# A change to a kernel

A Trainium2 kernel in Tile for eight cores. Each change is traced through the code before it is run; then its result is given, and at the end why.

## The inputs

From the reference program:

~~~python
D_MODEL = 1024
BATCH = 1
SEQ = 512
DEPTH = 2
CTX_LEN = 256
GRID_W = 64
HEAD_DIM = 64
FOURIER_W = 256
FOURIER_GROUPS = 4
ATTN_HEADS = 6
ATTN_KV_HEADS = 2
ATTN_GROUP = ATTN_HEADS // ATTN_KV_HEADS
ATTN_W = ATTN_HEADS * HEAD_DIM
KV_W = ATTN_KV_HEADS * HEAD_DIM
RWKV_HEADS = 6
RWKV_W = RWKV_HEADS * HEAD_DIM
MIX_W = FOURIER_W + ATTN_W + RWKV_W
WINDOW = 128
BLOCK = 128
ROPE_BASE = 10000.0
DECAY_LORA = 64
ICLR_LORA = 64
GATE_LORA = 128
CONV_W = 3
FFN_DIM = 2752
N_MOD = 9
NORM_EPS = 1e-6
GN_EPS = 64e-5
IN_WIDTHS = (FOURIER_W, ATTN_W, KV_W, KV_W, RWKV_W, RWKV_W, RWKV_W, DECAY_LORA, DECAY_LORA, ICLR_LORA, ICLR_LORA, GATE_LORA)
IN_W = FOURIER_W + ATTN_W + 2 * KV_W + 3 * RWKV_W + 2 * DECAY_LORA + 2 * ICLR_LORA + GATE_LORA
kernel_name = 'hybrid_fourier_swa_rwkv7_prefix_dit'
_drawn_inputs = setup_float32
def setup_float32(seed: int = 0) -> dict:
    key = jax.random.key(0)
    ks = jax.random.split(key, 32)
    L, D, F = DEPTH, D_MODEL, FFN_DIM
    f32 = jnp.float32
    def nrm(i, shape, scale):
        return jax.random.normal(ks[i], shape, f32) * scale
    return {
        'x': nrm(0, (BATCH, SEQ, D), 1.0),
        'c': nrm(1, (BATCH, D), 1.0),
        'ctx': nrm(2, (BATCH, CTX_LEN, D), 1.0),
        'c_ctx': nrm(3, (D,), 1.0),
        'mod_w': nrm(4, (L, D, N_MOD * D), 0.5 * D ** -0.5),
        'mod_b': nrm(5, (L, N_MOD * D), 0.02),
        'norm_g': 1.0 + nrm(6, (L, 6, D), 0.05),
        'ffn1_wi': nrm(7, (L, D, 2 * F), D ** -0.5),
        'ffn1_wo': nrm(8, (L, F, D), F ** -0.5),
        'mix_w_in': nrm(9, (L, D, IN_W), D ** -0.5),
        'mix_w_out': nrm(10, (L, MIX_W, D), MIX_W ** -0.5),
        'attn_sink': nrm(11, (L, ATTN_HEADS), 0.5),
        'rwkv_conv': nrm(12, (L, CONV_W, 3 * RWKV_W), 0.2).at[:, CONV_W // 2].add(1.0),
        'rwkv_w0': jax.random.uniform(ks[13], (L, 2, RWKV_W), f32, -6.0, 1.0),
        'rwkv_w2': nrm(14, (L, 2, DECAY_LORA, RWKV_W), 0.1),
        'rwkv_a0': nrm(15, (L, 2, RWKV_W), 0.5),
        'rwkv_a2': nrm(16, (L, 2, ICLR_LORA, RWKV_W), 0.5 * ICLR_LORA ** -0.5),
        'rwkv_g2': nrm(17, (L, GATE_LORA, RWKV_W), GATE_LORA ** -0.5),
        'rwkv_k_k': 0.85 + nrm(18, (L, RWKV_W), 0.05),
        'rwkv_k_a': 1.0 + nrm(19, (L, RWKV_W), 0.05),
        'rwkv_r_k': nrm(20, (L, RWKV_HEADS, HEAD_DIM), 0.1),
        'rwkv_ln_g': 1.0 + nrm(21, (L, RWKV_W), 0.05),
        'rwkv_ln_b': nrm(22, (L, RWKV_W), 0.02),
        'ffn2_wi': nrm(23, (L, D, 2 * F), D ** -0.5),
        'ffn2_wo': nrm(24, (L, F, D), F ** -0.5),
    }
def setup_float32(seed=0):
    import zlib
    import numpy as np
    out = dict(_drawn_inputs(seed))
    spreads = {}
    factors = {'attn_sink': 64.0,
     'rwkv_w2': 4.426,
     'rwkv_k_k': 15.117,
     'rwkv_k_a': 3.852,
     'rwkv_ln_g': 13.609,
     'rwkv_ln_b': 33.991}
    for name, (base, spread) in spreads.items():
        noise = np.random.default_rng([zlib.crc32(name.encode()), seed]).standard_normal(out[name].shape)
        drawn = base * np.exp(spread * noise) if base else spread * noise
        out[name] = jnp.asarray(drawn.astype(out[name].dtype))
    for name, factor in factors.items():
        out[name] = (out[name] * factor).astype(out[name].dtype)
    return out
def setup_inputs():
    return {k: jnp.asarray(v).astype(jnp.bfloat16) for k, v in setup_float32(0).items()}
~~~

## The kernel

This version passes the check below. Parts that the changes do not touch are left out, as marked.

~~~python
import numpy as np
import ml_dtypes
import concourse.bass as bass
from concourse import mybir
from concourse.kernels.custom_comms import mesh
F32 = mybir.dt.float32
BF = mybir.dt.bfloat16
ALU = mybir.AluOpType
ACT = mybir.ActivationFunctionType
AX = mybir.AxisListType
G8 = [list(range(8))]
AXES = ("core_a", "core_b", "hbm")
# ... lines 13 to 18 left out
O_F, O_Q, O_K, O_V, O_R, O_LW, O_LA, O_G = 0, 256, 640, 768, 896, 2048, 2176, 2304
# ... lines 20 to 31 left out
def _consts():
# ... lines 33 to 36 left out
    same = blk[:, None] == blk[None, :]
    lt = s[:, None] < s[None, :]
    le = s[:, None] <= s[None, :]
    st = [same & lt, same & lt.T]
# ... lines 41 to 54 left out
    i2 = np.concatenate([np.eye(64), np.eye(64)], 0).astype(np.float32)
# ... lines 56 to 66 left out
    rope = np.zeros((8, 128, 2, 2, 96), np.float32)
# ... lines 68 to 83 left out
        for R in range(8):
# ... lines 85 to 92 left out
        for R in range(8):
# ... lines 94 to 117 left out
PER_CORE = ("rope", "amask", "dft", "oh")
# ... lines 119 to 122 left out
class _Kern:
    def __init__(self, tc, ins, outs):
        self.tc, self.nc, self.ins, self.outs = tc, tc.nc, ins, outs
        self.flip = 0
    def ps(self, shape, dt=F32, tag="ps"):
        return self.psum.tile(shape, dt, name=tag, tag=tag, bufs={"ps": 5, "at": 2, "atp": 1}[tag])
    def after(self, dma, inst):
        if inst is not None:
            self.tc.add_manual_dep(dma.ins, inst.ins.name, mybir.DependencyInfo(mybir.DependencyClass.Sync, mybir.DependencyReason.DATA), reason="pace")
        return dma
    def load(self, out, in_):
        d = self.nc.sync.dma_start(out=out, in_=in_)
        self.after(d, self.gate)
        return d
    def feed(self, inst, n=1):
        self.gate = inst
# ... lines 139 to 144 left out
        mesh.tile_mesh_alltoall_device(self.tc, out, in_, replica_groups=G8, stream=stream)
    def copy(self, out, in_):
        self.flip ^= 1
        if self.flip:
            self.nc.scalar.copy(out, in_)
        else:
            self.nc.vector.tensor_copy(out, in_)
    def acopy(self, out, in_):
        self.nc.scalar.copy(out, in_)
    def vcopy(self, out, in_):
        self.nc.vector.tensor_copy(out, in_)
    def tt(self, out, a, b, op, eng=None):
        (eng or self.nc.vector).tensor_tensor(out=out, in0=a, in1=b, op=op)
    def stt(self, out, a, s, b, op0, op1):
        self.nc.vector.scalar_tensor_tensor(out=out, in0=a, scalar=s, in1=b, op0=op0, op1=op1)
    def mm(self, out, lhsT, rhs, start=True, stop=True):
        return self.nc.tensor.matmul(out, lhsT, rhs, start=start, stop=stop)
# ... lines 162 to 164 left out
        nc.scalar.activation(tmp, x, ACT.Exp, scale=-1.0)
        nc.scalar.activation(tmp, tmp, ACT.Ln, bias=self.b_one[0:n])
        nc.scalar.activation(out, tmp, ACT.Exp, scale=-1.0)
    def run(self):
        tc, nc, ins = self.tc, self.nc, self.ins
        self.gate = None
# ... lines 171 to 173 left out
        with tc.sbuf_pool(name="cst", bufs=1) as cst, tc.sbuf_pool(name="wts", bufs=2) as wts, \
# ... lines 175 to 178 left out
            with tc.sbuf_pool(name="ffnA", bufs=1, reuse_waits="tile") as p:
                self.rounds([self.ffn_in(0, 0, c, p) for c in range(3)])
                rest = self.ffn(0, 0, p, [], lambda c: self.chain(self.ffn_post(0, 0, c), self.mix_in(0, c)))
                self.drain(rest)
            self.mixer(0)
            with tc.sbuf_pool(name="ffnB", bufs=1, reuse_waits="tile") as p:
# ... lines 185 to 187 left out
                self.drain(rest)
            self.mixer(1)
            with tc.sbuf_pool(name="ffnC", bufs=1, reuse_waits="tile") as p:
                self.rounds([self.chain(self.mix_post(1, c), self.ffn_in(1, 1, c, p)) for c in range(2)])
                rest = self.ffn(1, 1, p, [], lambda c: self.chain(self.ffn_post(1, 1, c), self.final(c, p)))
                self.drain(rest)
# ... lines 194 to 198 left out
    def step(g):
        if g is not None:
            next(g, None)
    @staticmethod
    def drain(gens):
        for g in gens:
            for _ in g:
                pass
    @staticmethod
    def rounds(gens):
        live = list(gens)
# ... lines 210 to 218 left out
    def setup(self):
        tc, nc, ins, cst = self.tc, self.nc, self.ins, self.cst
# ... lines 221 to 224 left out
        C = {}
# ... lines 226 to 241 left out
        def ld(k):
# ... lines 243 to 246 left out
            src = h[bass.ds(pid, 1)].squeeze(0) if k in PER_CORE else h[:]
            self.load(t[:], src)
            C[k] = t
        self.C = C
        ld("ident")
        self.ident = C["ident"]
# ... lines 253 to 262 left out
        e0 = cst.tile([128, 96], BF, name="e0")
        nc.vector.memset(e0[:], 0.0)
        nc.vector.memset(e0[0:1, :], 1.0)
        self.e0 = e0
        self.RhT = cst.tile([128, 12, 96], BF, name="RhT")
        nc.gpsimd.memset(self.RhT[:], 0.0)
        self.xs = [cst.tile([128, 8, 32], F32, name="x%d" % c) for c in range(3)]
        pt = self.ps([128, 8, 96], BF)
        for k in range(8):
            nc.tensor.transpose(pt[:, k, :], xt[:, k * 128:(k + 1) * 128], self.ident[0:96, 0:96])
        for c in range(3):
            self.copy(self.xs[c][:], pt[:, :, 32 * c:32 * c + 32])
        pr = self.ps([128, 2, 128], BF)
        for i in range(2):
            nc.tensor.transpose(pr[:, i, :], rows[:, i, :], self.ident[:])
        rT = cst.tile([128, 2, 128], F32, name="rT")
# ... lines 279 to 283 left out
        th = cst.tile([128, 16], F32, name="cth")
        self.sigmoid(th[:], cT, th[:])
        scT = self.scT = cst.tile([128, 8, 2], BF, name="scT")
        self.tt(scT[:].rearrange("p k c -> p c k"), th[:].rearrange("p (c k) -> p c k", c=2), cT.rearrange("p (c k) -> p c k", c=2), ALU.mult)
        self.modA = cst.tile([128, L, 3, 8, 2], F32, name="modA")
        self.modB = cst.tile([128, L, 3, 8, 2], F32, name="modB")
        self.modC = cst.tile([128, L, 3, 8, 2], F32, name="modC")
        self.arT = cst.tile([128, 2, 6, 192], BF, name="arT")
        nc.gpsimd.memset(self.arT[:], 0.0)
        self.qzl = cst.tile([128, 3, 2, 64], BF, name="qzl")
        nc.gpsimd.memset(self.qzl[:], 0.0)
        self.qzc = cst.tile([128, 2, 3, 32], BF, name="qzc")
        nc.gpsimd.memset(self.qzc[:], 0.0)
        self.mbs = cst.tile([128, 8, 2, 128], BF, name="mbs")
        nc.gpsimd.memset(self.mbs[:], 0.0)
        self.lw2 = cst.tile([128, 2, 384], BF, name="lw2")
# ... lines 300 to 307 stand in the diff
        self.feed(self.msend, 3)
        self.gate = None
        mpc.__exit__(None, None, None)
        self.ld, self.arrs = ld, arrs
    def mods(self, l, mw, stream):
        nc, ins, mp = self.nc, self.ins, self.nrm
        for kk in range(4):
            self.load(mw[:, kk * 2:kk * 2 + 2, :], ins["mod_w"][l].rearrange("(k p) f -> p k f", p=128)[:, kk * 2:kk * 2 + 2, :])
        yield
        pm = self.ps([128, 9, 2])
        for k in range(8):
            if k == 4:
                yield
            for t in range(9):
                nc.tensor.matmul(pm[:, t, :], mw[:, k, t * 128:(t + 1) * 128], self.scT[:, k, :], start=k == 0 and t == 0, stop=k == 7, skip_group_check=True)
        msend = mp.tile([128, 18], F32, name="msend")
        self.msend = nc.vector.tensor_tensor(out=msend[:].rearrange("p (t c) -> p t c", c=2), in0=pm[:],
                                             in1=self.mbT[:, l, :].unsqueeze(2).to_broadcast([128, 9, 2]), op=ALU.add)
        mall = mp.tile([128, 8, 18], F32, name="mall")
        self.gather(mall[:], msend[:], stream)
        mv = mall[:].rearrange("p r f -> p (r f)").rearrange("p (i k c) -> p i k c", i=9, k=8)
        for j in range(3):
            gp = self.gT[:, l, 2 * j, :].unsqueeze(2).to_broadcast([128, 8, 2])
            gq = self.gT[:, l, 2 * j + 1, :].unsqueeze(2).to_broadcast([128, 8, 2])
            self.stt(self.modA[:, l, j], mv[:, 3 * j + 1], 1.0, gp, ALU.add, ALU.mult)
            nc.vector.tensor_copy(self.modB[:, l, j], mv[:, 3 * j])
            self.stt(self.modC[:, l, j], mv[:, 3 * j + 2], 0.5 if j != 1 else 1.0, gq, ALU.mult, ALU.mult)
    def rstd_of(self, c, pieces):
# ... lines 336 to 339 left out
        yield
        ms = self.ps([128, 32])
        for k in range(8):
            self.mm(ms[:], self.ones[:], sq[:, k, :], k == 0, k == 7)
# ... lines 344 to 372 left out
    def load_ffn(self, l, which):
        nc, ins, pid = self.nc, self.ins, self.pid
# ... lines 375 to 394 left out
    def ffn(self, l, which, p, pend, make_tail):
        tc, nc, ins = self.tc, self.nc, self.ins
# ... lines 397 to 400 left out
        def F(c, ft):
# ... lines 402 to 405 left out
            pg = self.ps([128, 2, 256])
# ... lines 407 to 411 left out
            tg = p.tile([128, 256], F32, name="tg", bufs=3)
# ... lines 413 to 420 left out
                po = self.ps([128, 2, 8, 32], tag="at")
# ... lines 422 to 431 left out
        st = self.step
# ... lines 433 to 440 left out
        with tc.manual_schedule(engines={mybir.EngineType.PE}):
            if pend:
                g1, g2 = pend
                FF(0, 0); st(g1); FF(0, 1); st(g1); FF(0, 2); st(g2)
                W(0, (0, 1)); st(g2); W(0, (2, 3)); FF(1, 0); st(g2); FF(1, 1); FF(1, 2)
                self.drain(pend)
# ... lines 447 to 450 left out
            if n == 3:
                FF(2, 0)
                st(t[0]); W(1, (0, 1)); st(t[0]); W(1, (2, 3)); FF(2, 1); st(t[0]); FF(2, 2)
                st(t[1]); W(2, (0, 1)); st(t[1]); W(2, (2, 3))
                self.feed(first[-1], 2 if (l, which) == (0, 1) else 99)
                self.drain(t[0:1])
            else:
                st(t[0]); W(1, (0, 1)); st(t[0]); W(1, (2, 3)); st(t[0])
                self.drain(t[0:1])
        return t[1:]
    def ffn_post(self, l, which, c):
        po = self.ps([128, 8, 32])
        recv = self.recvs[l, which, c]
        for r in range(8):
            self.mm(po[:].rearrange("p k t -> p (k t)"), self.ident[:], recv[:, r, :], r == 0, r == 7)
        yield from self.postnorm(l, 2 * which, c, [(0, po[:])])
    def load_mix(self, l):
        src = self.ins["mix_w_in"][l].rearrange("(k p) f -> p k f", p=128)
        def w(k):
            if k == 0:
                self.w_in = self.wmix.tile([128, 8, IN_W], BF, name="w_in", offset=0)
            self.load(self.w_in[:, k], src[:, k])
        return [lambda k=k: w(k) for k in range(8)] + [lambda: self.load_mix_small(l)]
    def load_mix_small(self, l):
        nc, ins = self.nc, self.ins
# ... lines 476 to 483 stand in the diff
        for i, k in enumerate(("rwkv_k_k", "rwkv_k_a", "rwkv_r_k", "rwkv_ln_g", "rwkv_ln_b")):
            a = ins[k][l:l + 1]
            if k == "rwkv_r_k":
                a = a.rearrange("o h d -> o (h d)")
            self.load(pr[:, i, :], a.to_broadcast([96, 384]))
        sk = self.wmix.tile([128, 6], BF, name="sink", offset=59904)
        self.load(sk[:], ins["attn_sink"][l:l + 1].to_broadcast([128, 6]))
# ... lines 491 to 496 left out
        self.g2, self.prow, self.sink = g2, pr, skf
        diag = self.wmix.tile([128, 27, 128], BF, name="diag", offset=38912)
        self.after(nc.gpsimd.tensor_tensor(out=diag[:], in0=self.ident[:].unsqueeze(1).to_broadcast([128, 27, 128]),
                                           in1=self.convT[:, l, :].unsqueeze(2).to_broadcast([128, 27, 128]), op=ALU.mult), self.gate)
        self.diag = diag
    def load_wout(self, l):
        wo = self.wmix.tile([128, 8, D], BF, name="w_out", offset=38912)
        src = self.ins["mix_w_out"][l].rearrange("(k p) f -> p k f", p=128)
        for kk in range(2):
            self.load(wo[:, 4 * kk:4 * kk + 4], src[:, 4 * kk:4 * kk + 4])
        self.w_out = wo
    def mixer(self, l):
        tc, nc, C = self.tc, self.nc, self.C
        ident = self.ident
        w = self.w_in
        with tc.sbuf_pool(name="mix%d" % l, bufs=1) as p:
            h = self.hm
            def proj(ps_ap, cols):
                for k in range(8):
                    self.mm(ps_ap, cols(k), h[:, k, 0:96], k == 0, k == 7)
            mixT = p.tile([128, 8, 96], BF, name="mixT")
            with tc.manual_schedule(engines={mybir.EngineType.PE, mybir.EngineType.DVE, mybir.EngineType.Activation, mybir.EngineType.Pool}):
                self.mix_pre(p, l, proj)
                self.rwkv_a(p, l, mixT)
# ... lines 521 to 526 stand in the diff
                self.out_proj(mixT, range(0, 5), (0,), n)
                if l == 0:
                    mods = self.mods(1, self.wmix.tile([128, 8, 1152], BF, name="mw1", offset=9216), "mods1")
                    self.step(mods)
                self.rwkv_ya()
                self.out_proj(mixT, range(0, 5), (1,), n)
                if l == 0:
                    self.step(mods)
                self.rwkv_c(p, l, mixT)
                self.out_proj(mixT, range(5, 8), (0, 1), n)
                if l == 0:
                    self.drain([mods])
    def out_proj(self, mixT, fts, halves, n):
        for i in halves:
            for d4 in range(4):
                dt = 4 * i + d4
                for ft in fts:
                    self.nc.tensor.matmul(self.halves[i][:, d4, 0:n], self.w_out[:, ft, dt * 128:(dt + 1) * 128], mixT[:, ft, 0:n],
                                          start=ft == 0 and d4 == 0, stop=ft == 7, skip_group_check=True)
    def fourier1(self, p, pz, ft):
        for R in range(8):
            self.mm(pz[:, ft, :], self.fvall[:, R, ft * 128:(ft + 1) * 128], self.C["dft"][:, R, :], R == 0, R == 7)
    def fourier2(self, p, pz, mixT):
        nc, C = self.nc, self.C
        cz = p.tile([128, 2, 192], BF, name="cz")
        nc.scalar.copy(cz[:], pz[:])
        py = self.ps([128, 2, 96], tag="at")
        for ft in range(2):
            self.mm(py[:, ft, :], C["cd"][:, 0, :], cz[:, ft, 0:96], True, False)
            self.mm(py[:, ft, :], C["cd"][:, 1, :], cz[:, ft, 96:192], False, True)
        nc.scalar.copy(mixT[:, 0:2, :], py[:])
    def attention(self, p, l, kall, fvall, mixT):
        nc, C = self.nc, self.C
        ident = self.ident
# ... lines 561 to 570 left out
        def S(j):
            s = p.tile([128, 768], F32, name="asc", tag="t%d" % (1 + j % 2))
            mx = p.tile([128, 2], F32, name="amx", bufs=2)
            for i in range(2):
                ps = self.ps([128, 384], tag="at")
                self.mm(ps[:], self.qzl[:, j].rearrange("p e t -> p (e t)"), kall[:, 4 * i:4 * i + 4, :].rearrange("p r t -> p (r t)"))
                nc.vector.tensor_tensor_reduce(out=s[:, i * 384:(i + 1) * 384], in0=ps[:], in1=am[:, 4 * i:4 * i + 4, :].rearrange("p r t -> p (r t)"),
                                               scale=1.0, scalar=self.sink[:, j:j + 1] if i == 0 else mx[:, 0:1], op0=ALU.add, op1=ALU.max,
# ... lines 579 to 598 left out
            ps = self.ps([96, 256], tag="at")
# ... lines 600 to 630 left out
        for a, j, hs, fs in ((0, 0, slice(0, 2), slice(0, 64)), (0, 2, slice(2, 3), slice(64, 128)),
                             (64, 0, slice(0, 1), slice(0, 64)), (64, 1, slice(1, 3), slice(64, 128))):
            k = hs.stop - hs.start
            self.tt(o[a:a + 64, hs, :], pol[a:a + 64, hs, fs], rd[a:a + 64, hs].unsqueeze(2).to_broadcast([64, k, 64]), ALU.mult)
        if l == 0:
            oc = p.tile([96, 2, 64], BF, name="aoc")
            self.tt(oc[:], poc, rd[0:96, 3:5].unsqueeze(2).to_broadcast([96, 2, 64]), ALU.mult)
        yield
        pt = self.ps([128, 3, 96], BF)
        for e in range(2):
            es_ = slice(64 * e, 64 * e + 64)
            for j in range(3):
                nc.tensor.transpose(pt[es_, j, 0:64], o[es_, j, :], ident[es_, es_])
        nc.scalar.copy(mixT[:, 2:5, 0:64], pt[:, :, 0:64])
        if l == 0:
            pt2 = self.ps([128, 2, 3, 32], BF)
            for e in range(2):
                for g in range(2):
                    nc.tensor.transpose(pt2[64 * e:64 * e + 64, g].rearrange("p t c -> p (t c)"), oc[:, g, :], ident[0:96, 0:96])
            for e in range(2):
                es_ = slice(64 * e, 64 * e + 64)
                self.vcopy(mixT[es_, 2:5, 64:96], pt2[es_].rearrange("p g t c -> p (g t) c")[:, e::2])
    def mix_pre(self, p, l, proj):
        nc, C = self.nc, self.C
        w, h, pr, cum = self.w_in, self.hm, self.prow, C["cum"]
        ident = self.ident
        id96 = ident[0:96, 0:96]
        zs = [slice(0, 384), slice(384, 768)]
        def v2(t):
            return t.rearrange("p (z c) -> p z c", z=2)
        def bz(t):
            return t.unsqueeze(1).to_broadcast([96, 2, 384])
        def h6(t):
            return t.rearrange("p (h d) -> p h d", h=6)
        bnd = p.tile([128, 8, 4], BF, name="bnd")
        nc.vector.tensor_copy(bnd[:, :, 0:2], h[:, :, 0:64:63])
        nc.vector.tensor_copy(bnd[:, :, 2:4], h[:, :, 64:96:31])
        ball = p.tile([128, 8, 32], BF, name="ball")
        self.gather(ball[:], bnd[:].rearrange("p k b -> p (k b)"), "halo")
# ... lines 670 to 695 stand in the diff
            for c in range(2):
# ... lines 697 to 702 stand in the diff
        zp = p.tile([128, 9, 100], BF, name="zp")
        rkv = self.rkv = p.tile([96, 3, 384], BF, name="rkv")
        r, k, v = rkv[:, 0, :], rkv[:, 1, :], rkv[:, 2, :]
        def project(g):
            pz = self.ps([128, 3, 100])
            for t in range(3):
                for kk in range(8):
                    self.mm(pz[:, t, :], w[:, kk, O_R + (3 * g + t) * 128:O_R + (3 * g + t + 1) * 128], h[:, kk, :], kk == 0, kk == 7)
            gs = slice(3 * g, 3 * g + 3)
            nc.vector.tensor_copy(zp[:, gs, 0:66:65], pz[:, :, 96:98])
# ... lines 713 to 727 stand in the diff
            for t, sc in dst:
                nc.scalar.activation(t[:, zs[z]], pc[:], ACT.Exp, scale=sc)
        arT = self.arT
        bT = p.tile([128, 6, 96], BF, name="bT")
        kTt = p.tile([128, 6, 96], BF, name="kTt")
        def featmaj(src, dst):
            pt = self.ps([128, 6, 96], BF)
            for j in range(6):
                nc.tensor.transpose(pt[:, j, :], src[:, j * 128:(j + 1) * 128], id96)
            if isinstance(dst, int):
                nc.scalar.copy(arT[0:64, 0, :, dst * 96:dst * 96 + 96], pt[0:64])
                nc.vector.tensor_copy(arT[64:128, 1, :, dst * 96:dst * 96 + 96], pt[64:128])
            else:
                nc.scalar.copy(dst[:], pt[:])
        Pin, Pinv, Pex, Pend = [p.tile([96, 768], BF, name=n) for n in ("Pin", "Pinv", "Pex", "Pend")]
        project(1)
        for z in range(2):
            cumul(z, z, (Pinv, -1.0), (Pin, 1.0))
        na = p.tile([96, 768], BF, name="na", tag="b")
        m1 = p.tile([96, 768], BF, name="m1", tag="kd")
        nc.vector.tensor_scalar(out=na[:], in0=at_[:], scalar1=-0.5, scalar2=-0.5, op0=ALU.mult, op1=ALU.add)
        nc.vector.tensor_scalar(out=m1[:], in0=at_[:], scalar1=0.5, scalar2=-0.5, op0=ALU.mult, op1=ALU.add)
        self.tt(v2(m1[:]), v2(m1[:]), bz(pr[:, 1, :]), ALU.mult)
        project(0)
        conv(1)
        naP = p.tile([96, 768], BF, name="naP")
        naE = p.tile([96, 768], BF, name="naE")
        at, rt, bt, kt = [p.tile([96, 768], BF, name=n) for n in ("at", "rt", "bt", "kt")]
        nc.vector.tensor_scalar(out=m1[:], in0=m1[:], scalar1=1.0, scalar2=None, op0=ALU.add)
        self.tt(naP[:], na[:], Pinv[:], ALU.mult)
# ... lines 758 to 761 left out
        for z in range(2):
            cumul(2 + z, z, (Pex, 1.0))
        self.tt(Pinv[:], m1[:], Pinv[:], ALU.mult)
        ss = p.tile([96, 6], F32, name="kkss")
        nc.vector.tensor_reduce(out=ss[:], in_=h6(sq[:]), axis=AX.X, op=ALU.add)
        nc.vector.tensor_scalar(out=ss[:], in0=ss[:], scalar1=1e-24, scalar2=None, op0=ALU.max)
        rn = p.tile([96, 6], F32, name="kkrn")
        nc.gpsimd.tensor_tensor(out=rn[:], in0=ss[:], in1=self.nhalf[0:96, 0:1].to_broadcast([96, 6]), op=ALU.pow)
        project(2)
        self.tt(v2(kt[:]), bz(k), v2(Pinv[:]), ALU.mult)
        conv(0)
        self.tt(v2(rt[:]), bz(r), v2(Pin[:]), ALU.mult)
        kkn = p.tile([96, 384], BF, name="kkn")
        self.stt(h6(kkn[:]), h6(kkr[:]), -1.0, rn[:].unsqueeze(2).to_broadcast([96, 6, 64]), ALU.mult, ALU.mult)
        self.tt(v2(at[:]), bz(kkn[:]), v2(Pex[:]), ALU.mult)
        self.tt(v2(bt[:]), bz(kkn[:]), v2(naP[:]), ALU.mult)
        pq = self.ps([128, 4, 96])
        for t in range(3):
            proj(pq[:, t, :], lambda k, t=t: w[:, k, O_Q + t * 128:O_Q + (t + 1) * 128])
# ... lines 781 to 817 stand in the diff
        ident = self.ident
        id96 = ident[0:96, 0:96]
        pr = self.prow
        at, rt, bT, kTt, kkn, na, naE, m1, Pend, qr, t2, gate, conv, lw = self.pre
        arT = self.arT
        rkv = self.rkv
        k = rkv[:, 1, :]
        def v2(t):
            return t.rearrange("p (z c) -> p z c", z=2)
        def bz(t):
            return t.unsqueeze(1).to_broadcast([96, 2, 384])
        mE = Pend
        S = self.wmix.tile([96, 12, 4, 96], BF, name="S", offset=0)
        mk, lev = C["mask"], C["lev"]
        def score(qi, j):
            z = j // 3
            pc = self.ps([96, 2, 2, 96])
            self.mm(pc[:].rearrange("p e q t -> p e (q t)"), (bT, kTt)[qi][:, j, :], arT[:, :, j, :])
            self.tt(S[:, 2 * j:2 * j + 2, 2 * qi, :], pc[:, :, 0, :], mk[:, z:z + 1, 0:96].to_broadcast([96, 2, 96]), ALU.mult)
            nc.scalar.copy(S[:, 2 * j:2 * j + 2, 2 * qi + 1, :], pc[:, :, 1, :])
        def xt(nm, o):
            return self.wmix.tile([96, 12, 96], BF, name=nm, tag=nm, offset=o, bufs=2)
        def levmul(out, i, eng, zz=(0, 1)):
            for z in zz:
                us = slice(6 * z, 6 * z + 6)
                eng.tensor_tensor(out=out[:, us, :], in0=S[:, us, 0, :], in1=lev[:, i, z:z + 1, :].to_broadcast([96, 6, 96]), op=ALU.mult)
        def qmask(q):
            for z in range(2):
                us = slice(6 * z, 6 * z + 6)
                nc.gpsimd.tensor_tensor(out=S[:, us, q, :], in0=S[:, us, q, :], in1=mk[:, z:z + 1, 96:192].to_broadcast([96, 6, 96]), op=ALU.mult)
        for j in range(6):
            score(0, j)
        XT, X = xt("XT", 18432), xt("X", 23040)
        for g in range(2):
            us = slice(6 * g, 6 * g + 6)
            levmul(XT, 0, nc.vector, (g,))
# ... lines 854 to 866 stand in the diff
        PT = p.tile([128, 768], F32, name="PT", tag="t1")
        Dg = p.tile([128, 12, 64], F32, name="Dg")
        LV = p.tile([96, 12, 64], BF, name="LV", tag="Pin")
        bend = kend = None
        self.dec = (naE, na, m1, Pend, gate, Dg)
        lo, hi = slice(0, 64), slice(64, 128)
        ql, qc = self.qzl, self.qzc
        for i in range(1, 6):
            last = i == 5
            Gp = xt("Gp", 13824)
            XTn = xt("XT", 18432)
            Xn = None if last else xt("X", 23040)
            for g in range(3):
                us = slice(4 * g, 4 * g + 4)
                pc = self.ps([96, 4, 96])
                for u in range(4):
# ... lines 883 to 888 stand in the diff
                us = slice(4 * g, 4 * g + 4)
                if not last:
                    pa = self.ps([96, 4, 96])
                    for u in range(4):
                        self.mm(pa[:, u, :], XT[:, 4 * g + u, :], Gp[:, 4 * g + u, :])
                    self.acopy(Xn[:, us, :], pa[:])
                pb = self.ps([96, 4, 96])
                for u in range(4):
                    self.mm(pb[:, u, :], Gp[:, 4 * g + u, :], XT[:, 4 * g + u, :])
                if g == 1:
                    self.vcopy(XTn[:, us, :], pb[:])
                else:
                    self.acopy(XTn[:, us, :], pb[:])
            X, XT = Xn, XTn
            if i == 1:
# ... lines 904 to 919 stand in the diff
                    nc.scalar.activation(PT[:, z * 384:(z + 1) * 384], pc[:], ACT.Exp)
# ... lines 921 to 926 stand in the diff
                        self.mm(pc[:, u, :], S[:, 6 * g + u, 2, :], v[:, u * 64:u * 64 + 64])
                    self.copy(LV[:, 6 * g:6 * g + 6, :], pc[:])
                for dl, dc, a, ts in ((ql[lo, 0:2, 0], qc[lo, 0, 0:3:2], lo, slice(0, 2)), (ql[lo, 0:1, 1], qc[lo, 0, 1:2], hi, slice(0, 1)),
                                      (ql[hi, 1:3, 1], qc[hi, 1, 0:3:2], hi, slice(1, 3)), (ql[hi, 2:3, 0], qc[hi, 1, 1:2], lo, slice(2, 3))):
                    self.tt(dl, qr[a, ts, 0:64], t2[a, ts, 0:64], ALU.add)
                    if l == 0:
                        self.tt(dc, qr[a, ts, 64:96], t2[a, ts, 64:96], ALU.add, nc.gpsimd)
                pz = self.ps([128, 2, 192], tag="at")
                self.fourier1(p, pz, 0)
            elif i == 4:
                bend = p.tile([96, 768], BF, name="bend", tag="b")
                kend = p.tile([96, 768], BF, name="kend", tag="kd")
                self.fourier1(p, pz, 1)
                self.tt(v2(bend[:]), bz(kkn[:]), v2(naE[:]), ALU.mult)
                self.tt(v2(kend[:]), bz(k), v2(mE[:]), ALU.mult)
# ... lines 942 to 950 stand in the diff
        v = self.vc
        Dg = self.dec[5]
        WU = self.wmix.tile([96, 12, 2, 64], BF, name="WU", offset=27648)
        for g in range(3):
            pc = self.ps([96, 4, 2, 64])
            for uu in range(4):
# ... lines 957 to 974 stand in the diff
            nc.scalar.copy(mbs[:, 3 * g:3 * g + 3, z, 64:128], pcs[zg][:, :, 1, :])
        mbr = self.wmix.tile([128, 8, 256], BF, name="mbr", offset=30720)
        self.a2a(mbr[:], mbs[:].rearrange("p s z f -> p s (z f)"), "mb")
        self.rw = (S, WU, rt, mbr)
    def rwkv_b(self, p, l, att):
        tc, nc, C = self.tc, self.nc, self.C
        ident = self.ident
        S, WU, rt, mbr = self.rw
# ... lines 983 to 985 left out
        def rh(g):
            pc = self.ps([128, 4, 96])
            for uu in range(4):
                u = 4 * g + uu
                us = slice(u * 64, u * 64 + 64)
                for o, ts in ((slice(0, 64), slice(0, 64)), (slice(64, 128), slice(64, 96))):
                    self.mm(pc[o, uu, ts], WU[:, u, 0, :], S[:, u, 1, ts], True, False)
                    self.mm(pc[o, uu, ts], rt[:, us], ident[0:96, ts], False, True)
            nc.scalar.copy(RhT[0:64, 4 * g:4 * g + 4, 0:64], pc[0:64, :, 0:64])
            nc.scalar.copy(RhT[64:128, 4 * g:4 * g + 4, 64:96], pc[64:128, :, 64:96])
        def yl(hds):
            if 0 in hds:
                self.ya = self.ps([96, 384])
            for hd in hds:
                hs = slice(hd * 64, hd * 64 + 64)
                for z in range(2):
                    u = 6 * z + hd
                    nc.tensor.matmul(self.ya[:, hs], S[:, u, 1, :], WU[:, u, 1, :], start=hd == 0 and z == 0, stop=False, skip_group_check=True)
                    nc.tensor.matmul(self.ya[:, hs], S[:, u, 3, :], v[:, hs], start=False, stop=False, skip_group_check=True)
        self.step(att)
        self.step(att)
        rh(0)
        self.step(att)
        self.step(att)
# ... lines 1010 to 1012 left out
        A = lambda: self.step(att)
# ... lines 1014 to 1018 left out
        Zs = self.wmix.tile([128, 8, 2, 64], BF, name="Zs", offset=34816)
        nc.gpsimd.memset(Zs[64:128, 0, 0, :], 0.0)
        nc.gpsimd.memset(Zs[64:128, 7, 1, :], 0.0)
        mv = mbr[:].rearrange("p r (z f) -> p r z f", z=2)
        for i in range(15):
            ctx = i < 8
            ii = i % 8
            src = slice(64, 128) if ctx else slice(0, 64)
            dst = slice(64, 128) if i < 7 else slice(0, 64)
            for z in range(2):
# ... lines 1029 to 1037 stand in the diff
                f()
        Zr = self.Zr = self.wmix.tile([128, 8, 128], BF, name="Zr", offset=36864)
        self.a2a(Zr[:], Zs[:].rearrange("p r z f -> p r (z f)"), "mb")
        self.drain([att])
    def bonus(self, p):
        nc = self.nc
        pr = self.prow
        gate = self.dec[4]
        rkv = self.rkv
        r, k, v = rkv[:, 0, :], rkv[:, 1, :], rkv[:, 2, :]
# ... lines 1048 to 1052 left out
        self.tt(lg[:], pr[:, 3, :], gate[:], ALU.mult, eng)
        self.ro = (rk, lg)
    def bonus2(self, p):
        nc, pr, gate, v = self.nc, self.prow, self.dec[4], self.rkv[:, 2, :]
        rk, lg = self.ro
        eng = nc.gpsimd
        rs = p.tile([96, 6], F32, name="rks")
        nc.vector.tensor_reduce(out=rs[:], in_=rk[:].rearrange("p (h d) -> p h d", h=6), axis=AX.X, op=ALU.add)
        bg = p.tile([96, 384], F32, name="bg", tag="qr")
        self.tt(bg[:].rearrange("p (h d) -> p h d", h=6), v.rearrange("p (h d) -> p h d", h=6), rs[:].unsqueeze(2).to_broadcast([96, 6, 64]), ALU.mult, eng)
        self.tt(bg[:], bg[:], pr[:, 4, :], ALU.add, eng)
        self.tt(bg[:], bg[:], gate[:], ALU.mult, eng)
        self.ro = (lg, bg)
    def rwkv_ya(self):
        for hd in range(6):
            hs = slice(hd * 64, hd * 64 + 64)
            for z in range(2):
                u = 6 * z + hd
                self.nc.tensor.matmul(self.ya[:, hs], self.RhT[:, u, :], self.Zr[:, hd, z * 64:z * 64 + 64], start=False, stop=z == 1, skip_group_check=True)
    def rwkv_c(self, p, l, mixT):
        nc = self.nc
        lg, bg = self.ro
        ya = self.ya
# ... lines 1076 to 1085 stand in the diff
        o = p.tile([96, 384], BF, name="yo")
        self.tt(o[:], y[:].rearrange("p h d -> p (h d)"), bg[:], ALU.add)
        pt = self.ps([128, 3, 96], BF)
        for t in range(3):
            nc.tensor.transpose(pt[:, t, :], o[:, t * 128:(t + 1) * 128], id96)
        nc.scalar.copy(mixT[:, 5:8, :], pt[:])
    def final(self, c, p):
# ... lines 1093 to 1096 left out
        for k in range(8):
            nc.tensor.transpose(pt[:, k, :], xb[:, k, :], self.ident[:])
        xo = p.tile([32, 1024], BF, name="xo%d" % c)
        nc.scalar.copy(xo[:], pt[:].rearrange("p k f -> p (k f)"))
# ... lines 1101 to 1103 left out
        yield
~~~

## The check

Each version is built for the chip and then run in the instruction-level simulator with its race detector on. The run must end, and the outputs must be finite and agree with the reference within bounds. A version can fail by a data race, a semaphore race, a deadlock, NaN or inf, wrong values, a read of memory that it has not written, or a refusal by the build. The simulator fills memory that was never written with NaN and refuses most reads of bytes that still belong to an earlier tile. Tile gives a tile its slot at its first write; tiles of one tag take their slots in the order in which the code first writes them, while other ready work may be reordered; a deadlock over slots is found when the kernel is built.

## Change 1, to the kernel above

~~~diff
--- before.py
+++ after.py
@@ -300,8 +300,12 @@
         nc.gpsimd.memset(self.lw2[:], 0.0)
         self.la2 = cst.tile([128, 2, 384], BF, name="la2")
         nc.gpsimd.memset(self.la2[:], 0.0)
-        self.lb = cst.tile([128, 2, 768], BF, name="lb")
-        nc.gpsimd.memset(self.lb[:], 0.0)
+        self.lwi = cst.tile([128, 2, 96], BF, name="lwi")
+        self.lai = cst.tile([128, 2, 96], BF, name="lai")
+        for t in (self.lwi, self.lai):
+            nc.gpsimd.memset(t[:], 0.0)
+            nc.gpsimd.memset(t[64:65, 0, :], 1.0)
+            nc.gpsimd.memset(t[0:1, 1, :], 1.0)
         self.lq += self.load_ffn(0, 0)
         self.drain([self.mods(0, mp.tile([128, 8, 1152], BF, name="mw0"), "mods0")])
         self.feed(None, 2)
@@ -476,8 +480,8 @@
         for z in range(2):
             self.load(self.lw2[64 * z:64 * z + 64, z, :], ins["rwkv_w2"][l, z])
             self.load(self.la2[64 * z:64 * z + 64, z, :], ins["rwkv_a2"][l, z])
-        self.load(self.lb[0:1, 0, :], ins["rwkv_w0"][l:l + 1].rearrange("o z c -> o (z c)"))
-        self.load(self.lb[0:1, 1, :], ins["rwkv_a0"][l:l + 1].rearrange("o z c -> o (z c)"))
+            self.load(self.lw2[64 - 64 * z:65 - 64 * z, z, :], ins["rwkv_w0"][l:l + 1, z])
+            self.load(self.la2[64 - 64 * z:65 - 64 * z, z, :], ins["rwkv_a0"][l:l + 1, z])
         g2 = self.wmix.tile([128, 384], BF, name="g2", offset=55296)
         self.load(g2[:], ins["rwkv_g2"][l])
         pr = self.wmix.tile([96, 5, 384], BF, name="prow", offset=56064)
@@ -521,6 +525,7 @@
             kall, fvall = self.kall, self.fvall
             with tc.manual_schedule(engines={mybir.EngineType.PE, mybir.EngineType.DVE, mybir.EngineType.Activation}):
                 self.rwkv_wu(p)
+                self.fourier2(p, self.pz, mixT)
                 self.rwkv_b(p, l, self.attention(p, l, kall, fvall, mixT))
                 self.halves = [self.ps([128, 4, 96], tag="at") for i in range(2)]
                 n = 96 if l == 0 else 64
@@ -670,26 +675,15 @@
         pl = self.ps([128, 3, 96])
         for i, o in enumerate((O_LW, O_LA, O_G)):
             proj(pl[:, i, :], lambda k, o=o: w[:, k, o:o + 128])
-        lw_in = p.tile([128, 96], BF, name="lw_in")
-        nc.scalar.activation(lw_in[:], pl[:, 0, :], ACT.Tanh)
-        la_in = p.tile([128, 96], BF, name="la_in")
-        nc.scalar.copy(la_in[:], pl[:, 1, :])
+        lwi, lai = self.lwi, self.lai
+        for z in range(2):
+            hs = slice(64 * z, 64 * z + 64)
+            nc.scalar.activation(lwi[hs, z, :], pl[hs, 0, :], ACT.Tanh)
+        for z in range(2):
+            hs = slice(64 * z, 64 * z + 64)
+            nc.vector.tensor_copy(lai[hs, z, :], pl[hs, 1, :])
         tg = p.tile([128, 96], F32, name="lg_t")
         nc.scalar.activation(tg[:], pl[:, 2, :], ACT.Tanh, scale=0.5)
-        lg_in = p.tile([128, 96], BF, name="lg_in")
-        nc.vector.tensor_scalar(out=lg_in[:], in0=tg[:], scalar1=0.5, scalar2=0.5, op0=ALU.mult, op1=ALU.add)
-        wt = p.tile([96, 768], F32, name="wt", tag="t1")
-        at_ = p.tile([96, 768], BF, name="at_")
-        for src, wgt, j, dst in ((lw_in, self.lw2, 0, wt), (la_in, self.la2, 1, at_)):
-            for z in range(2):
-                px = self.ps([96, 384])
-                self.mm(px[:], src[:], wgt[:, z, :], True, False)
-                self.mm(px[:], self.e0[:], self.lb[:, j, z * 384:(z + 1) * 384], False, True)
-                nc.scalar.activation(dst[:, zs[z]], px[:], ACT.Tanh, scale=0.5)
-        pg = self.ps([96, 384])
-        self.mm(pg[:], lg_in[:], self.g2[:])
-        gate = p.tile([96, 384], BF, name="gate")
-        nc.scalar.copy(gate[:], pg[:])
         bv = ball[:].rearrange("p r (k c e) -> p c e k r", k=8, c=2)
         for e in range(2):
             tmp = p.tile([128, 2, 8, 8], F32, name="halo%d" % e)
@@ -697,6 +691,19 @@
                 self.tt(tmp[:, c], bv[:, c, 1 - e], C["oh"][:, e:e + 1, :].to_broadcast([128, 8, 8]), ALU.mult)
             with nc.allow_low_precision("one-hot selection is exact"):
                 nc.vector.tensor_reduce(out=h[:, :, 96 + e:100:2].rearrange("p k c -> p c k"), in_=tmp[:], axis=AX.X, op=ALU.add)
+        lg_in = p.tile([128, 96], BF, name="lg_in")
+        nc.vector.tensor_scalar(out=lg_in[:], in0=tg[:], scalar1=0.5, scalar2=0.5, op0=ALU.mult, op1=ALU.add)
+        wt = p.tile([96, 768], F32, name="wt", tag="t1")
+        at_ = p.tile([96, 768], BF, name="at_")
+        for src, wgt, dst in ((lwi, self.lw2, wt), (lai, self.la2, at_)):
+            for z in range(2):
+                px = self.ps([96, 384])
+                self.mm(px[:], src[:, z, :], wgt[:, z, :])
+                nc.scalar.activation(dst[:, zs[z]], px[:], ACT.Tanh, scale=0.5)
+        pg = self.ps([96, 384])
+        self.mm(pg[:], lg_in[:], self.g2[:])
+        gate = p.tile([96, 384], BF, name="gate")
+        nc.scalar.copy(gate[:], pg[:])
         lw = p.tile([96, 768], BF, name="lw", tag="t2")
         cst = -0.5 * float(np.exp(-0.5))
         nc.vector.tensor_scalar(out=lw[:], in0=wt[:], scalar1=1.0, scalar2=cst, op0=ALU.add, op1=ALU.mult)
@@ -713,15 +720,19 @@
             nc.scalar.copy(zp[:, gs, 1:65], pz[:, :, 0:64])
             nc.vector.tensor_copy(zp[:, gs, 66:100:33], pz[:, :, 98:100])
             nc.vector.tensor_copy(zp[:, gs, 67:99], pz[:, :, 64:96])
-        def conv(q):
-            pc = self.ps([96, 384])
-            for t3 in range(3):
+        cps = {}
+        def conv(q, t3s=range(3)):
+            if 0 in t3s:
+                cps[q] = self.ps([96, 384])
+            pc = cps[q]
+            for t3 in t3s:
                 t = q * 3 + t3
                 for j in range(3):
                     self.gate = self.mm(pc[0:64, t3 * 128:(t3 + 1) * 128], zp[:, t, j:j + 64], self.diag[:, j * 9 + t, :], j == 0, j == 2)
                 for j in range(3):
                     self.mm(pc[64:96, t3 * 128:(t3 + 1) * 128], zp[:, t, 66 + j:66 + j + 32], self.diag[:, j * 9 + t, :], j == 0, j == 2)
-            nc.scalar.copy(rkv[:, q, :], pc[:])
+            if 2 in t3s:
+                nc.scalar.copy(rkv[:, q, :], pc[:])
         def cumul(i, z, *dst):
             pc = self.ps([96, 384])
             self.mm(pc[:], cum[:, i, :], lw[:, zs[z]])
@@ -781,37 +792,40 @@
         proj(pq[:, 3, :], lambda k: w[:, k, O_K:O_K + 128])
         qs = p.tile([128, 4, 96], BF, name="qs")
         featmaj(kt, kTt)
-        nc.scalar.copy(qs[:], pq[:])
-        for z in range(2):
-            cumul(3 - z, z, (Pend, 1.0))
         featmaj(rt, 1)
         featmaj(at, 0)
         featmaj(bt, bT)
-        pf = self.ps([96, 384])
-        for (o, a, n) in ((0, O_F, 256), (256, O_V, 128)):
-            for kk in range(8):
-                self.mm(pf[:, o:o + n], h[:, kk, 0:96], w[:, kk, a:a + n], kk == 0, kk == 7)
-        pp = self.ps([128, 4, 96])
-        self.mm(pp[:].rearrange("p t q -> p (t q)"), C["perm"][:], qs[:].rearrange("p t q -> p (t q)"))
-        fvs = p.tile([96, 384], BF, name="fvs")
-        nc.scalar.copy(fvs[:], pf[:])
+        nc.scalar.copy(qs[:], pq[:])
         qr = p.tile([128, 4, 96], F32, name="qr")
         t2 = p.tile([128, 4, 96], F32, name="qr2")
         rope = C["rope"]
         nc.gpsimd.tensor_tensor(out=qr[:, 3:4], in0=qs[:, 3:4], in1=rope[:, 0, 1:2, :], op=ALU.mult)
-        self.tt(t2[:, 3:4], pp[:, 3:4], rope[:, 1, 1:2, :], ALU.mult)
-        kT = p.tile([128, 96], BF, name="kTs")
-        self.tt(kT[:], qr[:, 3], t2[:, 3], ALU.add)
-        self.tt(t2[:, 0:3], pp[:, 0:3], rope[:, 1, 0:1, :].to_broadcast([128, 3, 96]), ALU.mult)
-        kall = self.kall = p.tile([128, 8, 96], BF, name="kall")
-        fvall = self.fvall = p.tile([96, 8, 384], BF, name="fvall")
-        with self.tc.collective(replica_groups=G8, shared_outs=[kall[:], fvall[:]], sems=2, stream="kv") as cc:
-            s2, s3 = cc.sems
-            i2 = cc.remote_dma_broadcast_einops(kall[:], kT[:], remote_sem=s2, repeat="R p f -> S p R f")
-            i3 = cc.remote_dma_broadcast_einops(fvall[:], fvs[:], remote_sem=s3, repeat="R p f -> S p R f")
-            cc.wait_inc(s2, i2, acquire=[kall[:]])
-            cc.wait_inc(s3, i3, acquire=[fvall[:]])
-        nc.gpsimd.tensor_tensor(out=qr[:, 0:3], in0=qs[:, 0:3], in1=rope[:, 0, 0:1, :].to_broadcast([128, 3, 96]), op=ALU.mult)
+        def mid():
+            pf = self.ps([96, 384])
+            for (o, a, n) in ((0, O_F, 256), (256, O_V, 128)):
+                for kk in range(8):
+                    self.mm(pf[:, o:o + n], h[:, kk, 0:96], w[:, kk, a:a + n], kk == 0, kk == 7)
+            pp = self.ps([128, 4, 96])
+            self.mm(pp[:].rearrange("p t q -> p (t q)"), C["perm"][:], qs[:].rearrange("p t q -> p (t q)"))
+            fvs = p.tile([96, 384], BF, name="fvs")
+            nc.scalar.copy(fvs[:], pf[:])
+            for z in range(2):
+                cumul(3 - z, z, (Pend, 1.0))
+            yield
+            self.tt(t2[:, 3:4], pp[:, 3:4], rope[:, 1, 1:2, :], ALU.mult)
+            kT = p.tile([128, 96], BF, name="kTs")
+            self.tt(kT[:], qr[:, 3], t2[:, 3], ALU.add)
+            self.tt(t2[:, 0:3], pp[:, 0:3], rope[:, 1, 0:1, :].to_broadcast([128, 3, 96]), ALU.mult)
+            kall = self.kall = p.tile([128, 8, 96], BF, name="kall")
+            fvall = self.fvall = p.tile([96, 8, 384], BF, name="fvall")
+            with self.tc.collective(replica_groups=G8, shared_outs=[kall[:], fvall[:]], sems=2, stream="kv") as cc:
+                s2, s3 = cc.sems
+                i2 = cc.remote_dma_broadcast_einops(kall[:], kT[:], remote_sem=s2, repeat="R p f -> S p R f")
+                i3 = cc.remote_dma_broadcast_einops(fvall[:], fvs[:], remote_sem=s3, repeat="R p f -> S p R f")
+                cc.wait_inc(s2, i2, acquire=[kall[:]])
+                cc.wait_inc(s3, i3, acquire=[fvall[:]])
+            nc.gpsimd.tensor_tensor(out=qr[:, 0:3], in0=qs[:, 0:3], in1=rope[:, 0, 0:1, :].to_broadcast([128, 3, 96]), op=ALU.mult)
+        self.mid = mid()
         self.pre = (at, rt, bT, kTt, kkn, na, naE, m1, Pend, qr, t2, gate, conv, lw)
     def rwkv_a(self, p, l, mixT):
         tc, nc, C = self.tc, self.nc, self.C
@@ -854,13 +868,14 @@
             self.tt(XT[:, us], XT[:, us], id96.unsqueeze(1).to_broadcast([96, 6, 96]), ALU.add)
         LTs = [xt("LT", 9216), xt("LT", 9216)] + [p.tile([96, 12, 96], BF, name="LT%d" % i) for i in (3, 4)] + [None]
         levmul(LTs[0], 1, nc.vector)
+        self.step(self.mid)
         for g in range(2):
             pt = self.ps([96, 6, 96], BF)
             for u in range(6):
                 nc.tensor.transpose(pt[:, u, :], XT[:, 6 * g + u, :], id96)
             self.acopy(X[:, 6 * g:6 * g + 6, :], pt[:])
-        conv(2)
         levmul(LTs[1], 2, nc.gpsimd)
+        self.drain([self.mid])
         vh = rkv[:, 2, :].rearrange("p (h d) -> p h d", h=6)
         vm = p.tile([96, 6], F32, name="vm")
         v = self.vc = p.tile([96, 384], BF, name="vc")
@@ -883,6 +898,8 @@
                     m = self.mm(pc[:, u, :], LTs[i - 1][:, 4 * g + u, :], X[:, 4 * g + u, :])
                 self.tt(Gp[:, us, :], pc[:], id96.unsqueeze(1).to_broadcast([96, 4, 96]), ALU.add)
                 if i == 1:
+                    conv(2, (g,))
+                if i == 2:
                     score(1, 2 * g)
                     score(1, 2 * g + 1)
             for g in range(3):
@@ -904,16 +921,14 @@
                 self.lq += self.load_ffn(l, 1)
                 self.feed(m, 5)
                 self.load_wout(l)
+                levmul(LTs[2], 3, nc.gpsimd)
+            elif i == 2:
                 nc.vector.tensor_reduce(out=vm[:], in_=vh, axis=AX.X, op=ALU.add)
                 nc.vector.tensor_scalar(out=vm[:], in0=vm[:], scalar1=1.0 / 64, scalar2=None, op0=ALU.mult)
-                levmul(LTs[2], 3, nc.gpsimd)
                 self.tt(v[:].rearrange("p (h d) -> p h d", h=6), vh, vm[:].unsqueeze(2).to_broadcast([96, 6, 64]), ALU.subtract, nc.gpsimd)
                 levmul(LTs[3], 4, nc.gpsimd)
                 LTs[4] = xt("LT", 9216)
-                self.tt(naE[:], na[:], Pend[:], ALU.mult)
-            elif i == 2:
                 levmul(LTs[4], 5, nc.gpsimd)
-                self.tt(Pend[:], m1[:], Pend[:], ALU.mult)
                 for z in range(2):
                     pc = self.ps([128, 384])
                     self.mm(pc[:], C["tot"][:], lw[:, z * 384:(z + 1) * 384])
@@ -921,6 +936,8 @@
                 qmask(1)
                 qmask(3)
             elif i == 3:
+                self.tt(naE[:], na[:], Pend[:], ALU.mult)
+                self.tt(Pend[:], m1[:], Pend[:], ALU.mult)
                 for g in range(2):
                     pc = self.ps([96, 6, 64])
                     for u in range(6):
@@ -942,9 +959,8 @@
                 nc.gpsimd.tensor_tensor(out=Dg[:], in0=PT[:].rearrange("p (u j) -> p u j", j=64),
                                         in1=C["i2"][:].unsqueeze(1).to_broadcast([128, 12, 64]), op=ALU.mult)
                 self.bonus(p)
-            else:
-                self.fourier2(p, pz, mixT)
         self.ra = (S, XT, at, LV, bend, kend, rt)
+        self.pz = pz
     def rwkv_wu(self, p):
         nc = self.nc
         S, XT, at, LV, bend, kend, rt = self.ra
@@ -957,18 +973,29 @@
                 u = 4 * g + uu
                 self.mm(pc[:, uu, 0, :], XT[:, u, :], at[:, u * 64:u * 64 + 64])
                 self.mm(pc[:, uu, 1, :], XT[:, u, :], LV[:, u, :])
-            self.copy(WU[:, 4 * g:4 * g + 4], pc[:])
+            if g == 1:
+                self.acopy(WU[:, 4 * g:4 * g + 4], pc[:])
+            else:
+                self.vcopy(WU[:, 4 * g:4 * g + 4], pc[:])
         mbs = self.mbs
         pcs = [self.ps([128, 3, 2, 64]) for _ in range(4)]
-        for o, rs in ((slice(0, 64), slice(0, 64)), (slice(64, 128), slice(64, 96))):
+        def tr(out, a, b, start=False):
+            nc.tensor.matmul(out, a, b, start=start, stop=False, skip_group_check=True)
+        halves = ((slice(0, 64), slice(0, 64)), (slice(64, 128), slice(64, 96)))
+        for o, rs in halves:
+            for zg in range(4):
+                for hh in range(3):
+                    hd = 3 * (zg % 2) + hh
+                    us = slice((6 * (zg // 2) + hd) * 64, (6 * (zg // 2) + hd) * 64 + 64)
+                    tr(pcs[zg][o, hh, 1, :], kend[rs, us], v[rs, hd * 64:hd * 64 + 64], hh == 0)
+        for o, rs in halves:
             for zg in range(4):
                 for hh in range(3):
                     hd = 3 * (zg % 2) + hh
                     u = 6 * (zg // 2) + hd
                     us = slice(u * 64, u * 64 + 64)
-                    self.mm(pcs[zg][o, hh, 0, :], WU[rs, u, 0, :], bend[rs, us])
-                    self.mm(pcs[zg][o, hh, 1, :], bend[rs, us], WU[rs, u, 1, :], True, False)
-                    self.mm(pcs[zg][o, hh, 1, :], kend[rs, us], v[rs, hd * 64:hd * 64 + 64], False, True)
+                    tr(pcs[zg][o, hh, 0, :], WU[rs, u, 0, :], bend[rs, us])
+                    tr(pcs[zg][o, hh, 1, :], bend[rs, us], WU[rs, u, 1, :])
         for zg in range(4):
             z, g = zg // 2, zg % 2
             self.tt(mbs[:, 3 * g:3 * g + 3, z, 0:64], pcs[zg][:, :, 0, :], Dg[:, 6 * z + 3 * g:6 * z + 3 * g + 3, :], ALU.add)
@@ -1029,9 +1056,13 @@
                 R = ii if z == 0 else 7 - ii
                 Rn = (i + 1) % 8 if z == 0 else 7 - (i + 1) % 8
                 pc = self.ps([128, 64])
-                self.mm(pc[dst, :], ident[src, src], mv[src, R, z, 64:128], True, False)
-                m = self.mm(pc[dst, :], mv[src, R, z, 0:64], Zs[src, R, z, :], False, True)
-                nc.vector.tensor_copy(Zs[dst, Rn, z, :], pc[dst, :])
+                if i == 7:
+                    self.mm(pc[dst, :], ident[src, src], mv[src, R, z, 64:128], True, False)
+                m = self.mm(pc[dst, :], mv[src, R, z, 0:64], Zs[src, R, z, :], i != 7, True)
+                if i == 7:
+                    nc.vector.tensor_copy(Zs[dst, Rn, z, :], pc[dst, :])
+                else:
+                    self.tt(Zs[dst, Rn, z, :], pc[dst, :], mv[src, R, z, 64:128], ALU.add)
                 if i == 0 and z == 0:
                     self.gate = m
             for f in fill[i]:
@@ -1076,10 +1107,10 @@
         id96 = self.ident[0:96, 0:96]
         y2 = p.tile([96, 6, 64], F32, name="y2", tag="t1")
         nc.scalar.activation(y2[:].rearrange("p h d -> p (h d)"), ya[:], ACT.Square)
+        st = p.tile([96, 3, 6], F32, name="yst")
+        nc.vector.tensor_reduce(out=st[:, 0], in_=y2[:], axis=AX.X, op=ALU.add)
         y = p.tile([96, 6, 64], F32, name="y", tag="kksq")
         self.tt(y[:].rearrange("p h d -> p (h d)"), ya[:], lg[:], ALU.mult)
-        st = p.tile([96, 3, 6], F32, name="yst")
-        nc.vector.tensor_reduce(out=st[:, 0], in_=y2[:], axis=AX.X, op=ALU.add)
         nc.scalar.activation(st[:, 1], st[:, 0], ACT.Ln, bias=self.b_gn[0:96], scale=1.0 / 64)
         nc.scalar.activation(st[:, 2], st[:, 1], ACT.Exp, scale=-0.5)
         self.tt(y[:], y[:], st[:, 2].unsqueeze(2).to_broadcast([96, 6, 64]), ALU.mult)
~~~

### Trace

**Step 1. Hunks in order.**
- Setup: `lb` goes. `lwi` and `lai` [128,2,96] come, zeroed, with rows of ones at `[64:65, 0]` and `[0:1, 1]`.
- `load_mix_small`: the w0/a0 biases now load into `lw2`/`la2`, row 64 for z=0 and row 0 for z=1.
- `mixer`: `fourier2` is called after `rwkv_wu`, using `self.pz` (tag "at").
- `mix_pre`, LoRA: halves are written into `lwi`/`lai`, the bias matmul is dropped, and the block moves below the halo selection.
- `conv`: can be issued one `t3` at a time, with its bank kept in `cps`.
- `mid()`: pf, pp, the Pend cumul, K rope and the kv collective become a generator, run from `rwkv_a`.
- `rwkv_a`: steps `mid` after `levmul(LTs[0]...)` and drains it later. conv(2), score(1), the vm/v work and naE move to later trips.
- `rwkv_wu`: copies pinned to engines, kend matmuls first, start flags changed.
- `rwkv_b`: for i != 7 the addend comes through a VectorE add.
- `rwkv_c`: `st` is moved up.

**Step 2. Bias folding.** Does the row of ones survive and meet the bias? For z=0 the activation writes `lwi[0:64, 0, :]`. Row 64 stays 1, rows 65 to 127 stay 0, and `lw2[64:65, 0, :]` holds w0[z=0]. For z=1 rows 64 to 127 are data, row 0 is 1, and `lw2[0:1, 1, :]` holds w0[z=1]. `ins["rwkv_w0"][l:l + 1, z]` is [1,384], matching its target. The remaining `lw2` rows come from the setup memset. One K=128 matmul gives the product plus bias, so the arithmetic agrees with the removed pair.

**Step 3. `conv` in pieces.** In trip i=1, g=0 allocates `cps[2]`, g=1 reuses it, and g=2 copies it to `rkv[:, 2, :]`. Each j==0 matmul has start set. That clears the written-bits of the bank over the written quadrants, not the data, and earlier columns are finished by then, so they survive. `diag` sits at offset 38912, where `load_wout` also places `w_out`; `self.load_wout(l)` is traced after both g loops of i=1, so the diag reads precede it. v is read from `vm` on at i=2, after the copy. This is sound.

**Step 4. `mid()` and its operands.** Among the reads in it are `w[:, kk, a:a + n]`, `h[:, kk, 0:96]`, `qs` and `lw`. Who owns the bytes of `w` when it runs? `w` is `self.w_in`, the tile `[128, 8, IN_W]` at `offset=0` of `wmix`. IN_W = 256+384+256+1152+128+128+128 = 2432, so the tile is 8*2432*2 = 38912 bytes and covers 0 to 38912 in each partition. That end equals the offset of `diag`.

A generator body runs only when stepped. `self.mid = mid()` in `mix_pre` traces nothing. The first step is `self.step(self.mid)` in `rwkv_a`, after these lines:
- `S = self.wmix.tile([96, 12, 4, 96], BF, name="S", offset=0)`: 9216 bytes, 0 to 9216.
- `for j in range(6): score(0, j)`: writes S.
- `XT, X = xt("XT", 18432), xt("X", 23040)`, with XT written by `levmul(XT, 0, ...)`.
- `LTs = [xt("LT", 9216), ...]`, with LT written by `levmul(LTs[0], 1, nc.vector)`.

All these lie inside 0 to 38912. Before the change the pf matmuls stood in `mix_pre`, as the last reads of `w_in` before `rwkv_a`. Now they come after S, XT and LT are first written.

**Step 5. The overlap in numbers.** pf reads columns O_F=0 to 256 and O_V=768 to 896 for every kk. Row kk begins at byte 4864*kk. kk=0 reads 0 to 512 and 1536 to 1792, inside S. kk=1 reads 4864 to 5376 and 6400 to 6656, inside S. kk=2 starts at 9728, inside the first LT buffer (9216 to 11520). kk=4 starts at 19456, inside the XT range that begins at 18432. The collision is with live data of the new tiles, not an unused tail.

**Step 6. What the ordering makes of it.** S takes its place at its first write, the `tensor_tensor` in `score(0, 0)` on VectorE. The bytes belong to `w_in` until its release, and a release depends on all accessors of the tile. The last accessors are now the 16 pf matmuls.

The queues by hand: PE is under `manual_schedule`, so its order is the code's order: score(0,0) to score(0,5), then pf. VectorE has the S mask of score 0 first, and it needs the release of `w_in`, so it waits for pf. Each score takes a "ps" bank of 5: scores 0 to 4 fill all five, and none frees before its S write. score(0,5) therefore gets no bank, PE stops there, and pf behind it is never reached. pf itself also needs a "ps" bank. The cycle is S write → `w_in` release → pf matmul → PE order and "ps" bank → S write. It depends on no timing and is the same in both layers. `wmix`'s creation is left out, but both tiles' offsets are printed.

Could it instead turn into a read of foreign bytes? Only if the slot were handed over before the last accessor, in which case pf would read S as weights; the release rule points to the cycle.

**Step 7. `fourier2`.** `pz` holds one "at" bank from i=3 on, and `py` takes the other. Attention's "at" tiles come after. It closes.

**Step 8. `rwkv_wu` flags.** For each bank zg and half o, the first matmul (kend, hh=0) has start, clearing bank × quadrants (0,1 or 2,3). hh=1 and hh=2 find clear bits and overwrite. Then `[hh, 0]` overwrites and `[hh, 1]` adds. The Trainium skill allows start only on the first matmul in a bank × quadrant with disjoint columns, and says the last flag has no observable effect. The sums are right.

**Step 9. `rwkv_b`.** For i=0 to 6, src and dst are both 64:128; for i=8 to 14 both are 0:64; i=7 crosses and keeps the identity matmul. The add reads one PSUM and one SBUF operand, which is legal on VectorE.

**Step 10. Moved vector work.** `LTs[4]` reuses the first LT buffer, last read at i=1. naE is written at i=3 and read at i=4. `Pend` is written in `mid` before both. `st` in `rwkv_c` is written before it is read. These close.

**Step 11. Weighing.** The one fault is certain on every schedule: pf in `mid` reads `w_in` after S, XT and LT claim its bytes. The forecast is a deadlock over space, found when the kernel is built; a refused read of foreign bytes is the less likely form.

Verdict before the run: it deadlocks (chance of passing: 6 in 100).

### Result

The version deadlocked.

~~~text
concourse.bass_interp.DeadlockException: Deadlock detected!
Tile sinkf_2823 (needed by I-2824, InstMemset from kernel.py::496) is waiting for a slot of tag 'offset=59936 bytes=32 bufs=1 align_bytes=32' of pool 'wmix' (bufs=1); all of that tag's slots are held by sinkf_570.
Tile mbr_1859 (needed by I-1862, InstRemoteDMABroadcastHostgenTriggerAnt from custom_comms/mesh.py::135) is waiting for a slot of tag 'offset=30720 bytes=4096 bufs=1 align_bytes=32' of pool 'wmix' (bufs=1); live tiles on the bytes of that tag's free slots: w_in_406.
Tile Zs_1967 (needed by I-1968, InstMemset from kernel.py::1047) is waiting for a slot of tag 'offset=34816 bytes=2048 bufs=1 align_bytes=32' of pool 'wmix' (bufs=1); live tiles on the bytes of that tag's free slots: w_in_406.
Tile S_1246 (needed by I-1249, InstTensorTensor from kernel.py::157) is waiting for a slot of tag 'offset=0 bytes=9216 bufs=1 align_bytes=32' of pool 'wmix' (bufs=1); live tiles on the bytes of that tag's free slots: w_in_406.
Tile ps_1267 (needed by I-1268, InstMatmult from kernel.py::161) is waiting for a slot of tag 'ps' (without tag= or offset=, a tile's tag is its name) of pool 'psum' (bufs=5); all of that tag's slots are held by ps_1247, ps_1251, ps_1255, ps_1259, ps_1263.
If the tiles on a line above must be live at the same time, raise bufs= for their tag or give some of them another tag.
If tiles on the same bytes must be live at the same time, give one of them other bytes, for example with offset= or a larger ring window.
Core 0, ins I-1250, InstTensorCopy from kernel.py::851 deadlocked waiting for instruction I-1249, InstTensorTensor from kernel.py::157 to complete in instruction I-1250
Core 0, ins I-1253, InstTensorTensor from kernel.py::157 deadlocked waiting for instruction I-1249, InstTensorTensor from kernel.py::157 to start in instruction I-1253
[cut]
~~~

## Trying a fix

Steps 4 to 6 found it: S_1246 (I-1249) waits on w_in_406, and ps_1267 (I-1268) on five held "ps" banks. The pf matmuls must be traced before score(0, 0); a first stage of mid, stepped in mix_pre, does that and leaves the rest deferred.

~~~diff
--- before.py
+++ after.py
@@ -806,8 +806,9 @@
                 for kk in range(8):
                     self.mm(pf[:, o:o + n], h[:, kk, 0:96], w[:, kk, a:a + n], kk == 0, kk == 7)
+            fvs = p.tile([96, 384], BF, name="fvs")
+            nc.scalar.copy(fvs[:], pf[:])
+            yield
             pp = self.ps([128, 4, 96])
             self.mm(pp[:].rearrange("p t q -> p (t q)"), C["perm"][:], qs[:].rearrange("p t q -> p (t q)"))
-            fvs = p.tile([96, 384], BF, name="fvs")
-            nc.scalar.copy(fvs[:], pf[:])
             for z in range(2):
                 cumul(3 - z, z, (Pend, 1.0))
@@ -827,4 +828,5 @@
             nc.gpsimd.tensor_tensor(out=qr[:, 0:3], in0=qs[:, 0:3], in1=rope[:, 0, 0:1, :].to_broadcast([128, 3, 96]), op=ALU.mult)
         self.mid = mid()
+        self.step(self.mid)
         self.pre = (at, rt, bT, kTt, kkn, na, naE, m1, Pend, qr, t2, gate, conv, lw)
     def rwkv_a(self, p, l, mixT):
~~~

The last printed reads of w_in now precede every score, so S can take bytes 0 to 9216. The pf bank is freed by the fvs copy, and no tile is added. The pp bank stays live over two cumul and two transpose banks, five in all, each with a consumer ahead of it. The remaining risk is a second fault that the build deadlock hid, in the moved work or the start flags of rwkv_wu. Chance of passing: 83 in 100.

The patched version passed the check.

The run confirms that the cycle is gone and that no second fault stood behind it under the check; the patched version was not run on a chip. The patch cures the fault for the check. The try's "must be traced before score(0, 0)" is stricter than the rule: the first write of S waits for the last use of `w_in`, so `pf` needs only a place in PE order that can be reached with a "ps" bank left for it. The place before the scores is one such place, and no run tried a later one. It gives up one part of the change: the `pf` matmuls and the `fvs` copy stand before the scores again, while `pp`, the `Pend` work, the K rope and the collective stay deferred. No run tested the other hunks alone.

## Why change 1 failed

The message shows the deciding rule: a tile placed by offset cannot take bytes on which another tile is live. By the release rule of step 6, a tile is live until its last accessor is done. A reader that stands in PE order behind matmuls whose PSUM banks are freed only after the new tile's first write can therefore hold up its own turn. In the earlier passing kernel `pf` stood in `mix_pre`, before any score, and that order protected these lines.

On a chip. The build stops while the instructions are being ordered, so no program exists and nothing reaches a chip.

The trace in hindsight. Steps 4 to 6 decided it, and they hold: the late body of `mid()`, the shared `offset=0`, and the closing of the cycle by five "ps" banks with `score(0,5)` stuck. Recounted, IN_W = 2432, 38912 bytes, and the row starts 4864, 9728 and 19456 agree.

The result settles the alternative left open in step 6: the cycle, not a refused read of foreign bytes. The message also prints offset 0 and `bufs=1` for S in `wmix`, whose creation is left out. The trace named no second fault, and none showed. The changes closed in steps 2, 3 and 7 to 10 are kept by the patched version.

To carry over. When matmuls move into a generator, find where it is first stepped and list the tiles at fixed offsets written before that point. If one lies on bytes of an operand the generator still reads, check whether PE order and the PSUM slots held by the earlier writes let those reads be reached.
